# A change to a kernel

A Trainium2 kernel in Tile. Each change is traced through the code before it is run; then its result is given, and at the end why.

## The inputs

From the reference program:

~~~python
D_MODEL = 1024
BATCH = 1
SEQ = 256
DEPTH = 1
GRID_W = 64
CTX_LEN = 256
N_MOD = 6
EPS = 1e-6
HGRN_HEADS = 8
HGRN_DK = 128
HGRN_DV = 128
HGRN_W = HGRN_HEADS * HGRN_DK
HGRN_CHUNK = 64
ATT_HEADS = 8
ATT_KV_HEADS = 2
ATT_GROUPS = ATT_HEADS // ATT_KV_HEADS
HEAD_DIM = 128
ATT_W = ATT_HEADS * HEAD_DIM
KV_W = ATT_KV_HEADS * HEAD_DIM
ROPE_AXIS_DIM = HEAD_DIM // 2
ROPE_THETA = 10000.0
Q_BLOCK = 128
N_BRANCH = 2
N_EXPERTS = 32
TOP_K = 4
D_EXPERT = 1024
SWIGLU_LIMIT = 7.0
SWIGLU_ALPHA = 1.702
IN_SIZES = (HGRN_W, HGRN_W, HGRN_W, HGRN_W, HGRN_W, ATT_W, KV_W, KV_W, D_MODEL, D_MODEL)
IN_COLS = sum(IN_SIZES)
kernel_name = "hybrid_hgrn2_gqa_moe_dit_layer"
_drawn_inputs = setup_inputs
def setup_inputs(seed: int = 0) -> dict:
    key = jax.random.key(seed)
    ks = jax.random.split(key, 24)
    f32 = jnp.float32
    D = D_MODEL
    def nrm(k, shape, scale):
        return jax.random.normal(k, shape, f32) * scale
    return {
        "x": nrm(ks[0], (BATCH, SEQ, D), 1.0),
        "c": nrm(ks[1], (BATCH, D), 1.0),
        "ctx": nrm(ks[2], (BATCH, CTX_LEN, D), 1.0),
        "c_ctx": nrm(ks[3], (D,), 1.0),
        "w_mod": nrm(ks[4], (DEPTH, D, N_MOD * D), 0.5 * D ** -0.5),
        "b_mod": nrm(ks[5], (DEPTH, N_MOD * D), 0.02),
        "norm_g": 1.0 + nrm(ks[6], (DEPTH, 4, D), 0.05),
        "w_in": nrm(ks[7], (DEPTH, D, IN_COLS), D ** -0.5),
        "hgrn_lb": nrm(ks[8], (2, DEPTH + 1, HGRN_W), 0.1) + jnp.arange(DEPTH + 1, dtype=f32)[None, :, None],
        "hgrn_norm_g": 1.0 + nrm(ks[9], (DEPTH, HGRN_DV), 0.05),
        "qk_norm_g": 1.0 + nrm(ks[10], (DEPTH, 2, HEAD_DIM), 0.05),
        "w_branch": nrm(ks[11], (DEPTH, N_BRANCH, HGRN_W, D), HGRN_W ** -0.5),
        "w_out": nrm(ks[12], (DEPTH, D, D), D ** -0.5),
        "router_w": nrm(ks[13], (DEPTH, D, N_EXPERTS), D ** -0.5),
        "router_b": nrm(ks[14], (DEPTH, N_EXPERTS), 0.01),
        "w_up": nrm(ks[15], (DEPTH, N_EXPERTS, D, 2 * D_EXPERT), D ** -0.5),
        "b_up": nrm(ks[16], (DEPTH, N_EXPERTS, 2 * D_EXPERT), 0.02),
        "w_down": nrm(ks[17], (DEPTH, N_EXPERTS, D_EXPERT, D), D_EXPERT ** -0.5),
        "b_down": nrm(ks[18], (DEPTH, N_EXPERTS, D), 0.02),
    }
def setup_inputs(seed=0):
    import zlib
    import numpy as np
    out = dict(_drawn_inputs(seed))
    spreads = {}
    factors = {'qk_norm_g': 4.889, 'router_b': 2.841, 'b_up': 8.0, 'b_down': 8.0}
    for name, (base, spread) in spreads.items():
        noise = np.random.default_rng([zlib.crc32(name.encode()), seed]).standard_normal(out[name].shape)
        drawn = base * np.exp(spread * noise) if base else spread * noise
        out[name] = __import__('jax').numpy.asarray(drawn.astype(out[name].dtype))
    for name, factor in factors.items():
        out[name] = (out[name] * factor).astype(out[name].dtype)
    return out
~~~

## The kernel

This version passes the check below. Parts that the changes do not touch are left out, as marked.

~~~python
import itertools
import numpy as np
import concourse.bass as bass
import concourse.tile as tile
from concourse import bass_utils, mybir
from concourse.bass import ds
from concourse.masks import make_identity
from concourse._compat import with_exitstack
F32 = mybir.dt.float32
F32R = mybir.dt.float32r
BF16 = mybir.dt.bfloat16
I32 = mybir.dt.int32
U8 = mybir.dt.uint8
AF = mybir.ActivationFunctionType
ALU = mybir.AluOpType
AX = mybir.AxisListType
PSUM = bass.MemoryType.PSUM
DRAM = bass.MemoryType.DRAM
P = 128
D = 1024
KT = 8
T = 256
EPS = 1e-6
NE = 32
CAP = 64
NPAIR = NE // 2
def view(ap, dims, offset=0):
    a = ap[:] if not isinstance(ap, bass.AP) else ap
    return bass.AP(a.tensor, a.offset + offset, [a.ap[0]] + [list(d) for d in dims])
@with_exitstack
def hybrid_layer(ctx, tc, x, c, ctx_in, c_ctx, w_mod, b_mod, norm_g, w_in, hgrn_lb, hgrn_norm_g,
# ... lines 32 to 35 left out
    cp = ctx.enter_context(tc.tile_pool(name="cp", bufs=1))
    dp = ctx.enter_context(tc.tile_pool(name="dp", bufs=1, space=DRAM))
    ident = cp.tile([P, P], F32, name="ident")
    make_identity(nc, ident)
    ones = cp.tile([P, P], F32, name="ones")
    dve.memset(ones, 1.0)
    epsc = cp.tile([P, 1], F32, name="epsc")
    dve.memset(epsc, EPS)
    masks = cp.tile([P, 5, 32], U8, name="masks")
    xt = cp.tile([P, 2, D], F32, name="xt")
    mod = cp.tile([P, 2, 48], F32, name="mod")
    bT = cp.tile([P, 48], F32, name="bT")
    gT = cp.tile([P, 32], F32, name="gT")
    csT = cp.tile([P, KT, 32], F32, name="csT")
    lb = cp.tile([P, 2, 8], F32, name="lb")
    omlb = cp.tile([P, 2, 8], F32, name="omlb")
    hg = cp.tile([P, 1], F32, name="hg")
    aff0 = cp.tile([P, 2, 8], F32, name="aff0")
    aff2 = cp.tile([P, 8], F32, name="aff2")
    rw = cp.tile([P, KT, NE], F32, name="rw")
    rbias = cp.tile([P, NE], F32, name="rbias")
    comb = cp.tile([P, 2, NE], F32, name="comb")
    posb = cp.tile([P, 2, NE], F32, name="posb")
    iota = cp.tile([P, CAP], F32, name="iota")
    combT = cp.tile([NE, T], F32, name="combT")
    cnt_i = cp.tile([P, 8], I32, name="cnt_i")
    bu3 = cp.tile([96, 2048], BF16, name="bu3")
    sel3 = cp.tile([96, NE], BF16, name="sel3")
    scr = dp.tile([NE, T], F32, name="scr")
    cscr = dp.tile([NE, 1], I32, name="cscr")
    lp = tc.alloc_tile_pool(name="lp", bufs=1)
    ip = tc.alloc_tile_pool(name="ip", bufs=1)
    ps = tc.alloc_tile_pool(name="ps", bufs=1, space=PSUM)
    def mmps(name):
        return ps.tile([P, 512], F32, tag="mm", bufs=4, name=name)
    def hgps(name):
        return ps.tile([P, 512], F32, tag="hg", bufs=2, name=name)
    def trps(name):
        return ps.tile([P, 512], F32, tag="tr", bufs=2, name=name)
    def raw_tile(name):
        return ip.tile([P, 2048], F32, tag="raw", bufs=3, name=name)
    ac = tc.alloc_tile_pool(name="ac", bufs=1, side="right")
    xp = tc.alloc_tile_pool(name="xp", bufs=1, side="right")
    crow = xp.tile([16, P], F32, name="crow")
    nc.sync.dma_start(crow[0:8], c.rearrange("b (k p) -> (b k) p", p=P))
    nc.sync.dma_start(crow[8:16], c_ctx.rearrange("(k p) -> k p", p=P))
    small = xp.tile([16, P], F32, name="small")
    nc.scalar.dma_start(small, b_mod[:, 0:2048].rearrange("l (k p) -> (l k) p", p=P))
    small_g = xp.tile([8, P], F32, name="small_g")
    nc.scalar.dma_start(small_g, norm_g[:, 0].rearrange("l (k p) -> (l k) p", p=P))
    small_2 = xp.tile([28, 256], F32, name="small_2")
    nc.scalar.dma_start(small_2[0:16], b_mod[:, 2048:6144].rearrange("l (k p) -> (l k) p", p=256))
    nc.scalar.dma_start(small_2[16:28], norm_g[:, 1:4].rearrange("l n (k p) -> (l n k) p", p=256))
    small_l = xp.tile([32, P], F32, name="small_l")
    nc.scalar.dma_start(small_l, hgrn_lb.rearrange("d l (k p) -> (d l k) p", p=P))
    xn = xp.tile([P, 4, D], F32, tag="xn", name="xn")
    xnT = xp.tile([P, KT, 512], F32, name="xnT")
    nc.sync.dma_start(xt, x.rearrange("b (t p) d -> p (b t) d", p=P))
    nc.sync.dma_start(xn[:, 2:4], ctx_in.rearrange("b (t p) d -> p (b t) d", p=P))
    def preload(func, nm):
        d = cp.tile([P, 1], F32, tag="dummy", bufs=2, name="d" + nm)
        tc.keep_in_program_order(act.activation(d, epsc, func))
    preload(AF.Sigmoid, "s0")
    csig = xp.tile([16, P], F32, name="csig")
# ... lines 100 to 114 left out
    lraw = xp.tile([P, 2, 2, 8], F32, name="lraw")
    dve.tensor_copy(lraw, t0[:, 192:224].rearrange("p (d l k) -> p d l k", d=2, l=2))
    def pairs(ap, k):
        return view(ap, [[2, P]], k // 2 * 256 + k % 2)
    def mod_columns(pm, f, rows, dims, start, nm):
        nb = f // P
        mr = lp.tile([P, 512], F32, tag="lt", bufs=2, name="mr" + nm)
        act.copy(mr[:, 0:f], pm[:, 0:f])
        pt = trps("pmt" + nm)
        for b in range(nb):
            src = mr[:, b * P:(b + 1) * P] if start < 16 else pairs(mr[:], b)
            pe.transpose(pt[:, b * P:(b + 1) * P], src, ident)
        for r in range(rows):
            md = [[dims[0], 2], [dims[1], 2], [1, nb]]
            dve.tensor_tensor(view(mod, md, r * 48 + start), view(pt, [[64, 2], [32, 2], [P, nb]], r),
                              view(bT, md, start), op=ALU.add)
    def mod_first(hv):
        pm = trps(f"pm0{hv}")
        wv = w_mod[0, :, 0:2048].rearrange("(q k p) (i f) -> p q k i f", k=2, p=P, i=2)
        for q in range(4):
            if q % 2 == 0:
                wq = lp.tile([P, 2, 2, 2, 512], F32, tag=("oh", "oa")[q // 2], name=f"wm0{hv}{q}")
# ... lines 137 to 143 left out
        mod_columns(pm, 256, 2, (8, 2), 4 * hv, f"0{hv}")
    def mod_steps(ch, acc):
        for k in range(KT):
            wr = raw_tile(f"wm{ch}_{k}")
# ... lines 148 to 159 left out
    def row_bcast(dst, psum, m, g, nm):
        col = lp.tile([P, 8], F32, tag="rbc", name="rbc" + nm)
        dve.tensor_mul(col, m, g)
        for hf in range(2):
            dg = lp.tile([P, 4, P], F32, tag="lt", bufs=2, name=f"rbd{nm}{hf}")
            dve.tensor_tensor(dg, view(ident, [[0, 4], [1, P]]), view(col, [[1, 4], [0, P]], 4 * hf), op=ALU.mult)
            pb = psum(f"rbp{nm}{hf}")
            pe.matmul(pb, ones, dg.rearrange("p a b -> p (a b)"), start=True, stop=True)
            c0 = 0
            for d in dst:
                w = min(d.shape[1], 512)
                for c in range(c0, c0 + d.shape[1], w):
                    if c // 512 == hf:
                        act.copy(d[:, c - c0:c - c0 + w].rearrange("q (j p i) -> q j i p", p=P, i=2),
                                 pb[:, c % 512:c % 512 + w].rearrange("q (j i p) -> q j i p", p=P, i=2))
                c0 += d.shape[1]
    def rstd_of(dst, ssq, n):
        act.activation(dst, ssq, AF.Sqrt, bias=epsc[:, 0:1], scale=1.0 / n)
        dve.reciprocal(dst, dst)
    def slab(src, nm, wr=None):
        wr = raw_tile("w" + nm) if wr is None else wr
        nc.sync.dma_start(wr.rearrange("p (k f) -> p k f", k=KT), src.rearrange("(k p) f -> p k f", p=P))
        def half(hf):
            hl = ip.tile([P, 2, 4, 256], F32R, tag="hl", bufs=2, name=f"hl{nm}{hf}")
            hi, lo = hl[:, 0], hl[:, 1]
            split(hi, lo, wr[:, hf * 1024:(hf + 1) * 1024].rearrange("p (k f) -> p k f", k=4))
            return hi, lo
        return half
    def split(hi, lo, src):
        act.copy(hi, src)
        dve.tensor_sub(lo, src, hi)
    def halves(t):
        return [t[:, 0:4], t[:, 4:8]]
    def mm3(o, a, b, k, opens, closes):
        i = pe.matmul(o, a[0], b[0], start=k == 0 and opens, stop=False)
        if k == 0 and not opens:
            tc.keep_in_program_order(i)
        pe.matmul(o, a[0], b[1], start=False, stop=False)
        pe.matmul(o, a[1], b[0], start=False, stop=k == KT - 1 and closes)
    def chan_major(sl, mh, ml, n, outs, hfs=(0, 1)):
        for hf in hfs:
            hi, lo = sl(hf)
            for cc in range(2):
                for kk in range(4):
                    k = hf * 4 + kk
                    wh, wl = hi[:, kk, cc * P:(cc + 1) * P], lo[:, kk, cc * P:(cc + 1) * P]
                    mm3(outs[cc], (wh, wl), (mh[hf][:, kk, 0:n], ml[hf][:, kk, 0:n]), k,
                        cc == 0 or n == 512, cc == 1 or n == 512)
    def tok_major(sl, mh, ml, tts, outs, hfs=(0, 1), closes=False):
        for hf in hfs:
            hi, lo = sl(hf)
            for i, tt in enumerate(tts):
                for kk in range(4):
                    k = hf * 4 + kk
                    th, tl = mh[hf][:, kk, tt * P:(tt + 1) * P], ml[hf][:, kk, tt * P:(tt + 1) * P]
                    mm3(outs[i], (th, tl), (hi[:, kk], lo[:, kk]), k, i % 2 == 0, i % 2 == 1 or closes)
    ssq = xp.tile([P, 4], F32, name="ssq")
    rs0 = xp.tile([P, 4], F32, name="rs0")
    for tt in range(4):
# ... lines 219 to 224 left out
        for tt in range(4):
            pe.transpose(pt[:, tt * P:(tt + 1) * P], xn[:, tt, k * P:(k + 1) * P], ident)
        act.copy(xnT[:, k], pt)
    uhl = [ip.tile([P, 2, 4, 512], F32R, tag="u", bufs=2, name=n) for n in ("uh", "ul")]
    uh, ul = [[t[:, hv] for hv in range(2)] for t in uhl]
    wi = w_in[0]
    def modulated(hv):
        ks_ = slice(4 * hv, 4 * hv + 4)
        for r in range(2):
            dve.scalar_tensor_tensor(aff0[:, r, ks_], mod[:, r, 8 + 4 * hv:12 + 4 * hv], 1.0, gT[:, ks_],
                                     op0=ALU.add, op1=ALU.mult)
        for k in range(4 * hv, 4 * hv + 4):
            for r in range(2):
                sl = xnT[:, k, r * 256:(r + 1) * 256]
                act.activation(sl, sl, AF.Identity, bias=mod[:, r, k:k + 1], scale=aff0[:, r, k:k + 1])
            dve.tensor_copy(uh[hv][:, k % 4], xnT[:, k])
            dve.tensor_sub(ul[hv][:, k % 4], xnT[:, k], uh[hv][:, k % 4])
    def part(sl, hf):
        hl = sl(hf)
        return lambda h: hl if h == hf else sl(h)
    def both(sl):
        hl = [sl(hf) for hf in range(2)]
        return lambda h: hl[h]
# ... lines 248 to 251 left out
    sl_i = slab(wi[:, 1024:1280], "i0", xp.tile([P, 4, D], F32, tag="xn", name="wi0").rearrange("p a b -> p (a b)")[:, 0:2048])
# ... lines 253 to 265 left out
    ropec = xp.tile([P, 2, P], F32, name="ropec")
    ropes = xp.tile([P, 2, P], F32, name="ropes")
    nc.sync.dma_start(ropec, rope_c.rearrange("(t p) d -> p t d", p=P))
    nc.sync.dma_start(ropes, rope_s.rearrange("(t p) d -> p t d", p=P))
    qkg = ac.tile([P, 2, P], F32, name="qkg")
    nc.sync.dma_start(qkg, qk_norm_g.rearrange("l a d -> (l a) d").partition_broadcast(P))
    rcs = []
    for i in range(2):
        cg = ac.tile([P, 2, P], F32, name=f"cg{i}")
        sg_ = ac.tile([P, 2, P], F32, name=f"sgr{i}")
# ... lines 276 to 283 left out
    lmax = xp.tile([P, 2, 8], F32, name="lmax")
# ... lines 285 to 287 left out
    lexp = xp.tile([P, 2, 2, 8], F32, name="lexp")
# ... lines 289 to 293 left out
    mrow = xp.tile([P, 32], I32, name="mrow")
    pool.iota(mrow, [[1, 32]], base=0, channel_multiplier=0)
    mcol = xp.tile([P, 32], I32, name="mcol")
# ... lines 297 to 299 left out
    mrf = xp.tile([P, 32], F32, name="mrf")
    dve.tensor_copy(mrf, mrow)
    mge = xp.tile([P, 2, 32], F32, name="mge")
# ... lines 303 to 306 left out
    ioti = xp.tile([P, CAP], I32, name="ioti")
# ... lines 308 to 310 left out
    mod1 = mod_steps(1, lp.tile([P, 2048], F32, tag="yh", name="macc1"))
    ohb = lp.tile([P, 2, KT, T], F32R, tag="oh", name="ohb")
    ohh, ohl = ohb[:, 0], ohb[:, 1]
    hp_ = tc.alloc_tile_pool(name="hp", bufs=1, side="right", reuse_waits="tile")
    L = 2 * T
    def hgrn_pair(pr_, qT, gsl, fl3, fc, vt):
        kek = lp.tile([P, 4096], F32, tag="oa", name=f"ke{pr_}")
# ... lines 318 to 343 left out
        st = hp_.tile([P, 4, P], F32, tag="st", name=f"st{pr_}")
        act.activation(st.rearrange("p a b -> p (a b)"), pst, AF.Copy, scale=-1.0)
        ks = hp_.tile([P, 2, L], F32, tag="ks", name=f"ks{pr_}")
        dve.tensor_scalar(ks, fl3[:, 0:2], -1.0, 1.0, op0=ALU.mult, op1=ALU.add)
        kd = hp_.tile([P, L], F32, tag="kd", name=f"kd{pr_}")
        dve.tensor_add(kd, ks[:, 0], ks[:, 1])
        qp = hp_.tile([P, 2, L], F32, tag="qp", name=f"qp{pr_}")
        dve.tensor_tensor(qp, view(qT, [[0, 2], [1, L]]), fl3[:, 1:3], op=ALU.mult)
        am = hp_.tile([P, 2, 2, T], F32, tag="am", name=f"am{pr_}")
        ad = hp_.tile([P, 4, 32], F32, tag="ad", name=f"ad{pr_}")
        pd = hgps(f"pd{pr_}")
        for tt in range(4):
# ... lines 356 to 360 left out
        for l in range(8):
# ... lines 362 to 403 left out
            if l < 7:
                tn = hp_.tile([P, 3, nb], F32, tag=f"tn{l}", name=f"tn{pr_}_{l}")
# ... lines 406 to 420 left out
        rs = ks[:, 1]
# ... lines 422 to 428 left out
    def up_bias(q):
        cs = slice(q * 512, (q + 1) * 512)
        bf_ = lp.tile([P, 512], F32, tag="lt", bufs=2, name=f"bf{q}")[0:NE]
        nc.scalar.dma_start(bf_, b_up[0, :, cs])
        for i in range(3):
            dve.tensor_copy(bu3[32 * i:32 * i + 32, cs], bf_)
            if i < 2:
                dve.tensor_sub(bf_, bf_, bu3[32 * i:32 * i + 32, cs])
    for pr_ in range(4):
        c0 = pr_ * 256
        for _ in range((0, 1, 1, 1)[pr_]):
            next(mod1)
        fl3 = hp_.tile([P, 3, L], F32, tag="fl3", name=f"fl3_{pr_}")
        fc = hp_.tile([P, 2, L], F32, tag="fc", name=f"fc_{pr_}")
        for d in range(2):
# ... lines 444 to 449 left out
            for cc in range(2):
                h = 2 * pr_ + cc
                sg = hp_.tile([P, 512], F32, tag="sg", bufs=2, name=f"sg{h}{d}")
# ... lines 453 to 458 left out
        for _ in range((0, 1, 1, 0)[pr_]):
# ... lines 460 to 466 left out
        vt = hp_.tile([P, 4, 256], F32, tag="vt", bufs=2, name=f"vt{pr_}")
# ... lines 468 to 470 left out
        for _ in range((0, 1, 1, 1)[pr_]):
# ... lines 472 to 474 left out
        qT = hp_.tile([P, 2, T], F32, tag="qT", name=f"qT{pr_}")
        act.copy(qT.rearrange("p a b -> p (a b)"), pq)
        sl = slab(wi[:, 4096 + c0:4096 + c0 + 256], f"g{pr_}")
        pg = mmps(f"pg{pr_}")
        chan_major(sl, uh, ul, T, [pg[:, 0:T], pg[:, T:512]])
        gsl = hp_.tile([P, 2, T], F32, tag="gsl", name=f"gsl{pr_}")
# ... lines 481 to 484 left out
    vah = ac.tile([P, 4, 256], F32R, name="vah")
    val = ac.tile([P, 4, 256], F32R, name="val")
    khT = ac.tile([P, 2, 512], F32R, name="khT")
    klT = ac.tile([P, 2, 512], F32R, name="klT")
    kss = ac.tile([P, 4, 2], F32, name="kss")
    qss = ac.tile([P, 2, 8], F32, name="qss")
    junk = ac.tile([P, P], F32, name="junk")
    def rope(dst, src, tab, tt, tmp):
        cg, sg_ = tab
        n = dst.shape[1]
        dve.tensor_tensor(dst, src, view(cg, [[0, n], [1, P]], tt * P), op=ALU.mult)
        for b in range(2):
            sb = src.rearrange("p n (a b f) -> p n a b f", a=2, b=2)
            tb = tmp.rearrange("p n (a b f) -> p n a b f", a=2, b=2)
            s5 = sg_.rearrange("p t (a b f) -> p t a b f", a=2, b=2)
            f0 = s5[:, tt, :, b]
            f0 = bass.AP(f0.tensor, f0.offset, [f0.ap[0], [0, n], f0.ap[1], f0.ap[2]])
            dve.tensor_tensor(tb[:, :, :, b], sb[:, :, :, 1 - b], f0, op=ALU.mult)
        dve.tensor_add(dst, dst, tmp)
# ... lines 504 to 506 left out
    for tt in range(4):
# ... lines 508 to 511 left out
        kr = ac.tile([P, 2, P], F32, tag="kr", bufs=2, name=f"kr{tt}")
        if tt < 2:
            tmp = ac.tile([P, 2, P], F32, tag="rtmp", bufs=1, name=f"ktmp{tt}")
# ... lines 515 to 530 left out
    oab = lp.tile([P, 2, KT, T], F32R, tag="oa", name="oab")
    oah, oal = oab[:, 0], oab[:, 1]
    for j in range(4):
# ... lines 534 to 536 left out
        for tt in range(2):
# ... lines 538 to 540 left out
            qr = ac.tile([P, 2, P], F32, tag="kr", bufs=2, name=f"qr{j}{tt}")
            tmp = ac.tile([P, 2, P], F32, tag="rtmp", bufs=1, name=f"qtmp{j}{tt}")
# ... lines 543 to 549 left out
    qrs = ac.tile([P, 2, 8], F32, name="qrs")
# ... lines 551 to 553 left out
    at = tc.alloc_tile_pool(name="at", bufs=1, side="right", reuse_waits="tile")
    mod2 = mod_steps(2, at.tile([P, 2048], F32, name="macc2"))
    def attn_head(h):
        g = h // 4
        ph = at.tile([P, 4, T], F32R, tag="ph", bufs=2, name=f"ph{h}")
        pl_ = at.tile([P, 4, T], F32R, tag="pl", bufs=2, name=f"plo{h}")
        for tt in range(2):
# ... lines 561 to 565 left out
            mx = at.tile([P, 4], F32, tag="mx", bufs=4, name=f"mx{h}{tt}")
            dve.reduce_max(mx[:, 0:1], pss, axis=AX.X)
            dve.tensor_scalar(mx[:, 1:2], mx[:, 0:1], qrs[:, tt, h:h + 1], -1.0, op0=ALU.mult, op1=ALU.mult)
            pr = at.tile([P, 512], F32, tag="pr", bufs=3, name=f"pr{h}{tt}")
# ... lines 570 to 583 left out
    yh = lp.tile([P, KT, T], F32, tag="yh", name="yh")
    def branch(br, j):
        sl = slab(wi[:, 6656 + br * 1024 + j * 256:6656 + br * 1024 + (j + 1) * 256], f"ga{br}{j}")
        pg = mmps(f"pga{br}{j}")
        chan_major(sl, uh, ul, T, [pg[:, 0:T], pg[:, T:512]])
        sg = lp.tile([P, 512], F32, tag="lt", bufs=2, name=f"sgm{br}{j}")
# ... lines 590 to 604 left out
        for _ in range((0, 0, 1, 1, 1, 1, 2, 2)[h]):
# ... lines 606 to 608 left out
    yTb = lp.tile([P, 2, KT, T], F32R, tag="oh", name="yTb")
# ... lines 610 to 615 left out
    mp = tc.alloc_tile_pool(name="mp", bufs=1, side="right", reuse_waits="tile")
    g1row = lp.tile([P, 2048], F32, tag="yh", name="g1row")
# ... lines 618 to 624 left out
    dve.tensor_tensor(rw, rw, view(aff2, [[1, KT], [0, NE]]), op=ALU.mult)
    lx = mp.tile([P, 2, NE], F32, name="lx")
    for tt in range(2):
        plx = hgps(f"plx{tt}")[:, 0:NE]
        for hf in range(2):
# ... lines 630 to 632 left out
            xq = lp.tile([P, 512], F32, tag="lt", bufs=2, name=f"xq{tt}{hf}")
# ... lines 634 to 638 left out
    tri = mp.tile([P, P], BF16, name="tri")
    onesb = mp.tile([P, P], BF16, name="onesb")
# ... lines 641 to 643 left out
    yg = mp.tile([P, 2, D], F32, tag="wd", name="yg")
    ssy = mp.tile([P, 2, 4], F32, name="ssy")
    ssx = mp.tile([P, 2, 2], F32, name="ssx")
    rsy = mp.tile([P, 2], F32, name="rsy")
    rsx = mp.tile([P, 2], F32, name="rsx")
    ply = [hgps(f"ply{tt}")[:, 0:NE] for tt in range(2)]
    for j in range(4):
# ... lines 651 to 660 left out
        cs = slice(j * 256, (j + 1) * 256)
        for tt in range(2):
# ... lines 663 to 666 left out
        for tt in range(2):
            for k in range(2):
                pe.transpose(pt[:, (2 * tt + k) * P:(2 * tt + k + 1) * P], pairs(yg[:, tt], 2 * j + k), ident)
        yq = lp.tile([P, 512], F32, tag="lt", bufs=2, name=f"yq{j}")
        dve.tensor_copy(yq[:, 0:256], pt[:, 0:256])
        act.copy(yq[:, 256:512], pt[:, 256:512])
        for tt in range(2):
# ... lines 674 to 677 left out
    lg = mp.tile([P, 2, NE], F32, name="lg")
    l2 = mp.tile([P, 2, NE], F32, name="l2")
    sel = mp.tile([P, 2, NE], BF16, name="sel")
    nsel = mp.tile([P, 2, NE], F32, name="nsel")
    nmx = mp.tile([P, 2, 4], F32, name="nmx")
    m8s = [mp.tile([P, 8], F32, tag="m8", bufs=2, name=f"m8{tt}") for tt in range(2)]
    for tt in range(2):
        dve.reduce_sum(rsy[:, tt:tt + 1], ssy[:, tt], axis=AX.X)
        rstd_of(rsy[:, tt:tt + 1], rsy[:, tt:tt + 1], D)
        for hf in range(2):
# ... lines 688 to 710 left out
    cntf = mp.tile([P, NE], F32, name="cntf")
    act.copy(cntf, ppos[:, 2 * NE:3 * NE])
    ps.release()
    ps = tc.alloc_tile_pool(name="ps2", bufs=1, space=PSUM, reuse_waits="tile")
    def misc(name):
        return ps.tile([P, 512], F32, tag="ms", bufs=2, name=name)
    def matmul(*args, **kw):
        tc.keep_in_program_order(pe.matmul(*args, **kw))
    def transpose(*args):
        tc.keep_in_program_order(pe.transpose(*args))
    acc = [[ps.tile([P, 512], F32, tag=f"acc{tt}{n}", name=f"acc{tt}{n}") for n in range(2)] for tt in range(2)]
    state = {}
    def combine_weights():
        for tt in range(2):
            act.activation(lg[:, tt], lg[:, tt], AF.Exp, bias=nmx[:, tt, 0:1])
            dve.tensor_mul(lg[:, tt], lg[:, tt], sel[:, tt])
            dve.reduce_sum(nmx[:, tt, 1:2], lg[:, tt], axis=AX.X)
            dve.reciprocal(nmx[:, tt, 2:3], nmx[:, tt, 1:2])
            dve.tensor_scalar(comb[:, tt], lg[:, tt], nmx[:, tt, 2:3], None, op0=ALU.mult)
        comr = nsel
        dve.tensor_scalar(comr, posb, float(CAP), None, op0=ALU.is_ge)
        dve.tensor_mul(comr, comr, comb)
        pct = misc("pct")
        for tt in range(2):
            transpose(pct[0:NE, tt * P:(tt + 1) * P], comb[:, tt], ident)
            transpose(pct[0:NE, T + tt * P:T + (tt + 1) * P], comr[:, tt], ident)
        dve.tensor_copy(combT, pct[0:NE, 0:T])
        combrT = mp.tile([NE, T], F32, tag="cw", bufs=3, name="combrT")
        dve.tensor_copy(combrT, pct[0:NE, T:2 * T])
        nc.gpsimd.dma_start(scr, combrT)
        cnti = mp.tile([P, NE], I32, name="cnti")
        dve.tensor_copy(cnti, cntf)
        nc.gpsimd.dma_start(cscr.rearrange("e o -> o e"), cnti[0:1])
        cm8 = mp.tile([P, 8], F32, name="cm8")
        dve.max(cm8, cntf)
        dve.tensor_copy(cnt_i, cm8)
        state["most"] = nc.values_load(cnt_i[0:1, 0:1], min_val=0, max_val=T)
        for tt in range(2):
            for n in range(2):
                matmul(acc[tt][n], combT[:, tt * P:(tt + 1) * P], bd[n], start=True, stop=False)
    up_slots = itertools.cycle([(mp, "wu", 3)] * 3 + [(ip, "u", 2)] * 2 + [(lp, "oa", 1), (lp, "oh", 1)])
    dn_slots = itertools.cycle([(ip, "raw", 3)] * 3 + [(ip, "hl", 2)] * 2 + [(mp, "wd", 1)])
    parts = [(0, 512), (512, 256), (768, 256)]
    def up_piece(e, j):
        pl, tag, n = next(up_slots)
        wt = pl.tile([P, 4096], F32, tag=tag, bufs=n, name=f"wu{e}_{j}")
        nc.sync.dma_start(wt, w_up[0, e, j * 256:(j + 1) * 256].rearrange("(p i) f -> p (i f)", i=2))
        return wt.rearrange("p (i f) -> p i f", i=2)
    def down_piece(e, q):
        pl, tag, n = next(dn_slots)
        wt = pl.tile([P, 2048], F32, tag=tag, bufs=n, name=f"wd{e}_{q}")
        nc.sync.dma_start(wt, w_down[0, e, q * 256:(q + 1) * 256].rearrange("(p i) f -> p (i f)", i=2))
        return wt.rearrange("p (i f) -> p i f", i=2)
    def part_piece(e, c0, w, q0, nq):
        pl, tag, n = next(dn_slots)
        wt = pl.tile([P, 2048], F32, tag=tag, bufs=n, name=f"wl{c0}_{q0}").rearrange("p (q i f) -> p q i f", q=nq, i=2)
        for q in range(nq):
            nc.sync.dma_start(wt[:, q], w_down[0, e, (q0 + q) * 256:(q0 + q + 1) * 256, c0:c0 + w]
                              .rearrange("(p i) f -> p i f", i=2))
        return wt
    def gather(g):
        oh = mp.tile([P, 2, 4, CAP], F32, tag="oh", bufs=1, name=f"oh{g}")
        for tt in range(2):
            dve.tensor_tensor(oh[:, tt], view(iota, [[0, 4], [1, CAP]]),
                              view(posb, [[1, 4], [0, CAP]], tt * NE + 4 * g), op=ALU.is_equal)
            act.activation(oh[:, tt], oh[:, tt], AF.Copy, scale=rsx[:, tt:tt + 1])
        xe = lp.tile([P, KT, 4 * CAP], F32, tag="yh", name=f"xe{g}")
        def part(k):
            pg = misc(f"pgx{g}{k}")[:, 0:4 * CAP]
            for tt in range(2):
                matmul(pg, pairs(xt[:, tt], k), oh[:, tt].rearrange("p e s -> p (e s)"), start=tt == 0, stop=tt == 1)
            if k % 2 == 0:
                act.activation(xe[:, k], pg, AF.Identity, bias=mod[:, 0, 24 + k:25 + k], scale=aff2[:, k:k + 1])
            else:
                dve.tensor_scalar(xe[:, k], pg, aff2[:, k:k + 1], mod[:, 0, 24 + k:25 + k], op0=ALU.mult, op1=ALU.add)
        return xe, part
    def scatter_weights(e):
        ow = mp.tile([P, 2, 2, CAP], F32, tag="ow", bufs=2, name=f"ow{e}")
        pt = misc(f"pcw{e}")
        for tt in range(2):
            dve.tensor_scalar(ow[:, tt], view(iota, [[0, 2], [1, CAP]]), posb[:, tt, e:e + 1], comb[:, tt, e:e + 1],
                              op0=ALU.is_equal, op1=ALU.mult)
            transpose(pt[:, tt * P:(tt + 1) * P], ow[:, tt].rearrange("p e s -> p (e s)"), ident)
        cw = mp.tile([P, T], F32, tag="cw", bufs=3, name=f"cw{e}")
        act.copy(cw, pt[:, 0:T])
        return cw
    def swiglu(glu_ps, lin_ps, gl, sg):
        dve.tensor_scalar(gl, glu_ps, 7.0, None, op0=ALU.min)
        act.activation(sg, gl, AF.Sigmoid, scale=1.702)
        dve.tensor_mul(gl, gl, sg)
        dve.tensor_scalar(sg, lin_ps, -7.0, 7.0, op0=ALU.max, op1=ALU.min)
        dve.scalar_tensor_tensor(gl, sg, 1.0, gl, op0=ALU.add, op1=ALU.mult)
        return gl
    def up(e, xe, part=None):
        el = e % 4
        pu = [ps.tile([P, 512], F32, tag=f"up{i}", name=f"pu{e}_{i}") for i in range(2)]
        bl = view(sel3, [[0, CAP]], e)
        for i in range(2):
            for hf in range(2):
                matmul(pu[i][hf * CAP:(hf + 1) * CAP], bl,
                          bu3[:, i * 1024 + hf * 512:i * 1024 + (hf + 1) * 512], start=True, stop=False)
        for k in range(KT):
            if k % 2 == 0:
                wt = up_piece(e, k // 2)
            if part and k + 2 < KT:
                part(k + 2)
            lhs = xe[:, k, el * CAP:(el + 1) * CAP]
            for i in range(2):
                for hf in range(2):
                    matmul(pu[i][hf * CAP:(hf + 1) * CAP], lhs,
                              wt[:, k % 2, i * 1024 + hf * 512:i * 1024 + (hf + 1) * 512],
                              start=False, stop=k == KT - 1)
        a, sg = [lp.tile([P, 512], F32, tag="lt", bufs=2, name=f"{n}{e}") for n in ("gl", "sg")]
        nh = 2 if e == NE - 1 else 1
        for hf in range(nh):
            cs = slice(hf * 512 // nh, (hf + 1) * 512 // nh)
            swiglu(pu[0][:, cs], pu[1][:, cs], a[:, cs], sg[:, cs])
        return a
    def transposed(e, a):
        pt = misc(f"pat{e}")
        for b in range(4):
            transpose(pt[:, b * P:(b + 1) * P], pairs(a[:], b), ident)
        aT = mp.tile([P, 4, P], F32, tag="aT", bufs=2, name=f"aT{e}")
        act.copy(aT.rearrange("p a b -> p (a b)"), pt)
        return aT
    def down(e, aT):
        py = misc(f"py{e}")
        for q in range(4):
            wt = down_piece(e, q)
            for i in range(2):
                k = 2 * q + i
                for n in range(2):
                    matmul(py[n * CAP:(n + 1) * CAP], aT[:, k % 4, (k // 4) * CAP:(k // 4 + 1) * CAP],
                              wt[:, i, n * 512:(n + 1) * 512], start=k == 0, stop=k == KT - 1)
        ysb = mp.tile([P, 512], F32, tag="ysb", bufs=2, name=f"ysb{e}")
        act.copy(ysb, py)
        return ysb
    def scatter(cw, ysb):
        for tt in range(2):
            for n in range(2):
                r = slice(n * CAP, (n + 1) * CAP)
                matmul(acc[tt][n], cw[r, tt * P:(tt + 1) * P], ysb[r], start=False, stop=False)
    bd = [mp.tile([P, 512], F32, tag="ysb", bufs=2, name=f"bd{n}")[0:NE] for n in range(2)]
    for n in range(2):
        nc.gpsimd.dma_start(bd[n], b_down[0, :, n * 512:(n + 1) * 512])
    xe, part = gather(0)
    part(0)
    part(1)
    act_of, sums = {}, []
    def second(e):
        aT, cw = transposed(e, act_of.pop(e)), scatter_weights(e)
        if sums:
            scatter(*sums.pop())
        sums.append((cw, down(e, aT)))
    for e in range(NE - 1):
        act_of[e] = up(e, xe, part if e == 0 else None)
        if e == 0:
            combine_weights()
        else:
            second(e - 1)
        if e % 4 == 3:
            xe, part = gather(e // 4 + 1)
            for k in range(KT):
                part(k)
    second(NE - 2)
    scatter(*sums.pop())
    with tc.If(state["most"] > CAP):
        xf = mp.tile([P, 2, D], F32, tag="wd", bufs=1, name="xf")
        for tt in range(2):
            dve.tensor_scalar(xf[:, tt], xt[:, tt], rsx[:, tt:tt + 1], None, op0=ALU.mult)
        tTf = ip.tile([P, KT, T], F32, tag="hl", bufs=2, name="tTf")
# ... lines 882 to 887 left out
        with tc.For_i(0, NE, 1) as ev:
            ci = mp.tile([1, 1], I32, tag="ci", name="ci")
            nc.gpsimd.dma_start(ci, cscr[ds(ev, 1)])
            load = nc.values_load(ci, min_val=0, max_val=T)
            with tc.If(load > CAP):
                cr = mp.tile([P, 2], F32, tag="cr", name="cr")
                nc.gpsimd.dma_start(cr, scr[ds(ev, 1)].rearrange("e (t p) -> p (e t)", p=P))
                aTf = mp.tile([P, KT, T], F32, tag="wd", bufs=1, name="aTf")
                def piece(src, nm):
                    wt = ip.tile([P, 2048], F32, tag="raw", bufs=3, name=nm).rearrange("p (k f) -> p k f", k=KT)
                    for j in range(4):
                        nc.gpsimd.dma_start(wt[:, 2 * j:2 * j + 2],
                                            src[:, j * 256:(j + 1) * 256].rearrange("e (p i) f -> p (e i) f", i=2))
                    return wt
                for s in range(4):
                    bb = lp.tile([P, 512], F32, tag="lt", bufs=2, name=f"fbb{s}")
# ... lines 904 to 909 left out
                    for tt in range(2):
                        hb = lp.tile([P, 512], F32, tag="lt", bufs=2, name=f"fh{s}{tt}")
                        for i in range(2):
                            pu = ps.tile([P, 512], F32, tag=f"up{i}", name=f"fpu{s}{tt}{i}")[:, 0:256]
# ... lines 914 to 917 left out
                        gf = [mp.tile([P, T], F32, tag="ow", bufs=2, name=f"f{n}{s}{tt}") for n in ("gl", "sg")]
# ... lines 919 to 924 left out
                for s in range(4):
                    cs = slice(s * 256, (s + 1) * 256)
                    wt = piece(w_down[0, ds(ev, 1), :, cs], f"fwd{s}")
                    for tt in range(2):
# ... lines 929 to 931 left out
                        fy = lp.tile([P, 512], F32, tag="lt", bufs=2, name=f"fy{s}{tt}")
# ... lines 933 to 936 left out
    e = NE - 1
    g3 = [mp.tile([P, 512], F32, tag=t, bufs=n, name="g3" + t) for t, n in (("oh", 1), ("aT", 2))]
    row_bcast(g3, misc, mod[:, 0, 40:48], gT[:, 24:32], "b")
    aT = transposed(e, up(e, xe))
    cw = scatter_weights(e)
    preload(AF.Sqrt, "sq1")
    jk = lp.tile([P, 512], F32, tag="lt", bufs=2, name="jk")
    fs = mp.tile([P, 2, len(parts)], F32, name="fs")
    rsf = mp.tile([P, 2], F32, name="rsf")
    og = lp.tile([P, 2, D], F32, tag="yh", name="og")
    for n, (c0, w) in enumerate(parts):
        cs, bs = slice(c0, c0 + w), slice(c0 % 512, c0 % 512 + w)
        py = misc(f"py{e}_{n}")[:, 0:w]
        nq = 1024 // w
        wt = [part_piece(e, c0, w, q0, nq) for q0 in range(0, 4, nq)]
# ... lines 952 to 956 left out
        ysb = mp.tile([P, 512], F32, tag="ysb", bufs=2, name=f"ysb{e}_{n}")[:, 0:w]
        dve.tensor_copy(ysb, py)
        for tt in range(2):
# ... lines 960 to 965 left out
    for n, (c0, w) in enumerate([(0, 256), (256, 384), (640, 384)]):
        for tt in range(2):
# ... lines 968 to 975 left out
_INS = ["x", "c", "ctx", "c_ctx", "w_mod", "b_mod", "norm_g", "w_in", "hgrn_lb", "hgrn_norm_g", "qk_norm_g",
        "w_branch", "w_out", "router_w", "router_b", "w_up", "b_up", "w_down", "b_down"]
def _rope_tables():
    pos = np.arange(T)
    inv = (np.float32(10000.0) ** (-np.arange(0, 64, 2, dtype=np.float32) / np.float32(64))).astype(np.float32)
    cs, sn = [], []
    for axis in (pos // 64, pos % 64):
        ang = axis.astype(np.float32)[:, None] * inv[None, :]
        co, si = np.cos(ang), np.sin(ang)
        cs += [co, co]
        sn += [-si, si]
    return np.concatenate(cs, 1).astype(np.float32), np.concatenate(sn, 1).astype(np.float32)
def kernel(**inputs):
# ... lines 989 to 992 left out
    rc, rs = _rope_tables()
    named += [("rope_c", rc), ("rope_s", rs)]
    for name, a in named:
        arrays[f"in_{name}_dram"] = a
        args.append(nc.dram_tensor(f"in_{name}_dram", a.shape, mybir.dt.from_np(a.dtype), kind="ExternalInput").ap())
    args.append(nc.dram_tensor("out_0_dram", (1, T, D), F32, kind="ExternalOutput").ap())
# ... lines 999 to 1003 left out
~~~

## The check

Each version is built for the chip and then run in the instruction-level simulator with its race detector on. The run must end, and the outputs must be finite and agree with the reference within bounds. A version can fail by a data race, a semaphore race, a deadlock, NaN or inf, wrong values, a read of memory that it has not written, or a refusal by the build. The simulator fills memory that was never written with NaN and refuses most reads of bytes that still belong to an earlier tile. Tile gives a tile its slot at its first write; tiles of one tag take their slots in the order in which the code first writes them, while other ready work may be reordered; a deadlock over slots is found when the kernel is built. The race detector takes semaphore waits and drains, with what follows from them, as order. Queue order serves between TensorE's matmuls and transposes, except in the row-tile case below; on another engine it does not order a compute instruction's write after an earlier compute instruction's read, whatever the distance. It also counts as data races, when nothing orders them, two engines on one PSUM bank and 32-partition quadrant, reads included; two matmuls from different row tiles of one tiling mode into one bank and quadrant; and two Pool instructions in which different Q7 cores both read or both write the same 16 partitions, the cores being counted from each operand's start partition. Most reads of SBUF or PSUM bytes last written under another tensor's name are refused, padding included.

## Change 1, to the kernel above

~~~diff
--- before.py
+++ after.py
@@ -57,7 +57,7 @@
     comb = cp.tile([P, 2, NE], F32, name="comb")
     posb = cp.tile([P, 2, NE], F32, name="posb")
     iota = cp.tile([P, CAP], F32, name="iota")
-    combT = cp.tile([NE, T], F32, name="combT")
+    combT = cp.tile([P, T], F32, name="combT")
     cnt_i = cp.tile([P, 8], I32, name="cnt_i")
     bu3 = cp.tile([96, 2048], BF16, name="bu3")
     sel3 = cp.tile([96, NE], BF16, name="sel3")
@@ -157,11 +157,11 @@
             pe.matmul(pm[32 * j:32 * j + 32], ones[:, 0:32], acc[:, j * 512:(j + 1) * 512], start=True, stop=True)
         mod_columns(pm, 512, 1, (8, 4), 16 * ch, str(ch))
         yield
-    def row_bcast(dst, psum, m, g, nm):
+    def row_bcast(dst, psum, m, g, nm, dgs=None):
         col = lp.tile([P, 8], F32, tag="rbc", name="rbc" + nm)
         dve.tensor_mul(col, m, g)
         for hf in range(2):
-            dg = lp.tile([P, 4, P], F32, tag="lt", bufs=2, name=f"rbd{nm}{hf}")
+            dg = lp.tile([P, 4, P], F32, tag="lt", bufs=2, name=f"rbd{nm}{hf}") if dgs is None else dgs[hf]
             dve.tensor_tensor(dg, view(ident, [[0, 4], [1, P]]), view(col, [[1, 4], [0, P]], 4 * hf), op=ALU.mult)
             pb = psum(f"rbp{nm}{hf}")
             pe.matmul(pb, ones, dg.rearrange("p a b -> p (a b)"), start=True, stop=True)
@@ -718,56 +718,85 @@
         tc.keep_in_program_order(pe.matmul(*args, **kw))
     def transpose(*args):
         tc.keep_in_program_order(pe.transpose(*args))
-    acc = [[ps.tile([P, 512], F32, tag=f"acc{tt}{n}", name=f"acc{tt}{n}") for n in range(2)] for tt in range(2)]
-    state = {}
-    def combine_weights():
+    def upps(e):
+        return [ps.tile([P, 512], F32, tag=f"up{i}", name=f"pu{e}_{i}") for i in range(2)]
+    def softmax():
         for tt in range(2):
             act.activation(lg[:, tt], lg[:, tt], AF.Exp, bias=nmx[:, tt, 0:1])
             dve.tensor_mul(lg[:, tt], lg[:, tt], sel[:, tt])
             dve.reduce_sum(nmx[:, tt, 1:2], lg[:, tt], axis=AX.X)
             dve.reciprocal(nmx[:, tt, 2:3], nmx[:, tt, 1:2])
             dve.tensor_scalar(comb[:, tt], lg[:, tt], nmx[:, tt, 2:3], None, op0=ALU.mult)
+        cm8 = mp.tile([P, 8], F32, name="cm8")
+        dve.max(cm8, cntf)
+        dve.tensor_copy(cnt_i, cm8)
+    def combine_weights(bd):
         comr = nsel
         dve.tensor_scalar(comr, posb, float(CAP), None, op0=ALU.is_ge)
         dve.tensor_mul(comr, comr, comb)
+        combr = mp.tile([P, 2, P], F32, tag="ow", bufs=2, name="combr")
+        dve.tensor_copy(combr.rearrange("p t (r e) -> p t r e", r=4), view(comb, [[NE, 2], [0, 4], [1, NE]]))
         pct = misc("pct")
         for tt in range(2):
-            transpose(pct[0:NE, tt * P:(tt + 1) * P], comb[:, tt], ident)
+            transpose(pct[:, tt * P:(tt + 1) * P], combr[:, tt], ident)
             transpose(pct[0:NE, T + tt * P:T + (tt + 1) * P], comr[:, tt], ident)
-        dve.tensor_copy(combT, pct[0:NE, 0:T])
-        combrT = mp.tile([NE, T], F32, tag="cw", bufs=3, name="combrT")
+        dve.tensor_copy(combT, pct[:, 0:T])
+        combrT = mp.tile([NE, T], F32, tag="ow", bufs=2, name="combrT")
         dve.tensor_copy(combrT, pct[0:NE, T:2 * T])
         nc.gpsimd.dma_start(scr, combrT)
         cnti = mp.tile([P, NE], I32, name="cnti")
         dve.tensor_copy(cnti, cntf)
         nc.gpsimd.dma_start(cscr.rearrange("e o -> o e"), cnti[0:1])
-        cm8 = mp.tile([P, 8], F32, name="cm8")
-        dve.max(cm8, cntf)
-        dve.tensor_copy(cnt_i, cm8)
-        state["most"] = nc.values_load(cnt_i[0:1, 0:1], min_val=0, max_val=T)
-        for tt in range(2):
-            for n in range(2):
-                matmul(acc[tt][n], combT[:, tt * P:(tt + 1) * P], bd[n], start=True, stop=False)
-    up_slots = itertools.cycle([(mp, "wu", 3)] * 3 + [(ip, "u", 2)] * 2 + [(lp, "oa", 1), (lp, "oh", 1)])
-    dn_slots = itertools.cycle([(ip, "raw", 3)] * 3 + [(ip, "hl", 2)] * 2 + [(mp, "wd", 1)])
+        for tt in range(2):
+            for r in range(4):
+                rs = slice(NE * r, NE * r + NE)
+                matmul(acc[tt][r // 2][:, r % 2 * 256:r % 2 * 256 + 256], combT[rs, tt * P:(tt + 1) * P], bd[rs],
+                       start=False, stop=False, tile_position=(NE * r, 0))
     parts = [(0, 512), (512, 256), (768, 256)]
+    MID = 15
+    class Ring:
+        def __init__(self, slots, pieces):
+            self.slots, self.pieces, self.n = itertools.cycle(slots), pieces, len(slots)
+            self.sent, self.got, self.limit = {}, 0, len(pieces)
+        def send(self):
+            if len(self.sent) + self.got < self.limit:
+                i = len(self.sent) + self.got
+                self.sent[i] = self.pieces[i](*next(self.slots))
+        def fill(self, n):
+            for _ in range(n):
+                self.send()
+        def take(self):
+            return self.sent[self.got]
+        def done(self):
+            del self.sent[self.got]
+            self.got += 1
+            self.send()
     def up_piece(e, j):
-        pl, tag, n = next(up_slots)
-        wt = pl.tile([P, 4096], F32, tag=tag, bufs=n, name=f"wu{e}_{j}")
-        nc.sync.dma_start(wt, w_up[0, e, j * 256:(j + 1) * 256].rearrange("(p i) f -> p (i f)", i=2))
-        return wt.rearrange("p (i f) -> p i f", i=2)
+        def send(pl, tag, n):
+            wt = pl.tile([P, 4096], F32, tag=tag, bufs=n, name=f"wu{e}_{j}")
+            nc.sync.dma_start(wt, w_up[0, e, j * 256:(j + 1) * 256].rearrange("(p i) f -> p (i f)", i=2))
+            return wt.rearrange("p (i f) -> p i f", i=2)
+        return send
     def down_piece(e, q):
-        pl, tag, n = next(dn_slots)
-        wt = pl.tile([P, 2048], F32, tag=tag, bufs=n, name=f"wd{e}_{q}")
-        nc.sync.dma_start(wt, w_down[0, e, q * 256:(q + 1) * 256].rearrange("(p i) f -> p (i f)", i=2))
-        return wt.rearrange("p (i f) -> p i f", i=2)
+        def send(pl, tag, n):
+            wt = pl.tile([P, 2048], F32, tag=tag, bufs=n, name=f"wd{e}_{q}")
+            nc.sync.dma_start(wt, w_down[0, e, q * 256:(q + 1) * 256].rearrange("(p i) f -> p (i f)", i=2))
+            return wt.rearrange("p (i f) -> p i f", i=2)
+        return send
     def part_piece(e, c0, w, q0, nq):
-        pl, tag, n = next(dn_slots)
-        wt = pl.tile([P, 2048], F32, tag=tag, bufs=n, name=f"wl{c0}_{q0}").rearrange("p (q i f) -> p q i f", q=nq, i=2)
-        for q in range(nq):
-            nc.sync.dma_start(wt[:, q], w_down[0, e, (q0 + q) * 256:(q0 + q + 1) * 256, c0:c0 + w]
-                              .rearrange("(p i) f -> p i f", i=2))
-        return wt
+        def send(pl, tag, n):
+            wt = pl.tile([P, 2048], F32, tag=tag, bufs=n, name=f"wl{c0}_{q0}").rearrange("p (q i f) -> p q i f", q=nq, i=2)
+            for q in range(nq):
+                nc.sync.dma_start(wt[:, q], w_down[0, e, (q0 + q) * 256:(q0 + q + 1) * 256, c0:c0 + w]
+                                  .rearrange("(p i) f -> p i f", i=2))
+            return wt
+        return send
+    ups = Ring([(mp, "wu", 3)] * 3 + [(ip, "u", 2)] * 2 + [(lp, "oa", 1), (lp, "oh", 1)],
+               [up_piece(e, j) for e in range(NE) for j in range(4)])
+    downs = Ring([(ip, "raw", 3)] * 3 + [(ip, "hl", 2)] * 2 + [(mp, "wd", 1)],
+                 [down_piece(e, q) for e in range(NE - 1) for q in range(4)]
+                 + [part_piece(NE - 1, c0, w, q0, 1024 // w) for c0, w in parts for q0 in range(0, 4, 1024 // w)])
+    downs.limit = 4 * (MID + 1)
     def gather(g):
         oh = mp.tile([P, 2, 4, CAP], F32, tag="oh", bufs=1, name=f"oh{g}")
         for tt in range(2):
@@ -775,15 +804,18 @@
                               view(posb, [[1, 4], [0, CAP]], tt * NE + 4 * g), op=ALU.is_equal)
             act.activation(oh[:, tt], oh[:, tt], AF.Copy, scale=rsx[:, tt:tt + 1])
         xe = lp.tile([P, KT, 4 * CAP], F32, tag="yh", name=f"xe{g}")
-        def part(k):
-            pg = misc(f"pgx{g}{k}")[:, 0:4 * CAP]
+        def part(k, pg, e0, n):
+            cs = slice(e0 * CAP, (e0 + n) * CAP)
             for tt in range(2):
-                matmul(pg, pairs(xt[:, tt], k), oh[:, tt].rearrange("p e s -> p (e s)"), start=tt == 0, stop=tt == 1)
+                matmul(pg, pairs(xt[:, tt], k), oh[:, tt, e0:e0 + n].rearrange("p e s -> p (e s)"), start=tt == 0, stop=tt == 1)
             if k % 2 == 0:
-                act.activation(xe[:, k], pg, AF.Identity, bias=mod[:, 0, 24 + k:25 + k], scale=aff2[:, k:k + 1])
+                act.activation(xe[:, k, cs], pg, AF.Identity, bias=mod[:, 0, 24 + k:25 + k], scale=aff2[:, k:k + 1])
             else:
-                dve.tensor_scalar(xe[:, k], pg, aff2[:, k:k + 1], mod[:, 0, 24 + k:25 + k], op0=ALU.mult, op1=ALU.add)
+                dve.tensor_scalar(xe[:, k, cs], pg, aff2[:, k:k + 1], mod[:, 0, 24 + k:25 + k], op0=ALU.mult, op1=ALU.add)
         return xe, part
+    def gather_rest(part, g, e0):
+        for k in range(KT):
+            part(k, misc(f"pgx{g}{k}")[:, 0:(4 - e0) * CAP], e0, 4 - e0)
     def scatter_weights(e):
         ow = mp.tile([P, 2, 2, CAP], F32, tag="ow", bufs=2, name=f"ow{e}")
         pt = misc(f"pcw{e}")
@@ -801,25 +833,26 @@
         dve.tensor_scalar(sg, lin_ps, -7.0, 7.0, op0=ALU.max, op1=ALU.min)
         dve.scalar_tensor_tensor(gl, sg, 1.0, gl, op0=ALU.add, op1=ALU.mult)
         return gl
-    def up(e, xe, part=None):
-        el = e % 4
-        pu = [ps.tile([P, 512], F32, tag=f"up{i}", name=f"pu{e}_{i}") for i in range(2)]
-        bl = view(sel3, [[0, CAP]], e)
+    def up_bias_of(e):
+        pu, bl = upps(e), view(sel3, [[0, CAP]], e)
         for i in range(2):
             for hf in range(2):
                 matmul(pu[i][hf * CAP:(hf + 1) * CAP], bl,
-                          bu3[:, i * 1024 + hf * 512:i * 1024 + (hf + 1) * 512], start=True, stop=False)
+                       bu3[:, i * 1024 + hf * 512:i * 1024 + (hf + 1) * 512], start=True, stop=False)
+        return pu
+    def up(e, xe, pu=None):
+        el = e % 4
+        pu = up_bias_of(e) if pu is None else pu
         for k in range(KT):
-            if k % 2 == 0:
-                wt = up_piece(e, k // 2)
-            if part and k + 2 < KT:
-                part(k + 2)
+            wt = ups.take()
             lhs = xe[:, k, el * CAP:(el + 1) * CAP]
             for i in range(2):
                 for hf in range(2):
                     matmul(pu[i][hf * CAP:(hf + 1) * CAP], lhs,
-                              wt[:, k % 2, i * 1024 + hf * 512:i * 1024 + (hf + 1) * 512],
-                              start=False, stop=k == KT - 1)
+                           wt[:, k % 2, i * 1024 + hf * 512:i * 1024 + (hf + 1) * 512],
+                           start=False, stop=k == KT - 1)
+            if k % 2 == 1:
+                ups.done()
         a, sg = [lp.tile([P, 512], F32, tag="lt", bufs=2, name=f"{n}{e}") for n in ("gl", "sg")]
         nh = 2 if e == NE - 1 else 1
         for hf in range(nh):
@@ -836,45 +869,59 @@
     def down(e, aT):
         py = misc(f"py{e}")
         for q in range(4):
-            wt = down_piece(e, q)
+            wt = downs.take()
             for i in range(2):
                 k = 2 * q + i
                 for n in range(2):
                     matmul(py[n * CAP:(n + 1) * CAP], aT[:, k % 4, (k // 4) * CAP:(k // 4 + 1) * CAP],
                               wt[:, i, n * 512:(n + 1) * 512], start=k == 0, stop=k == KT - 1)
+            downs.done()
         ysb = mp.tile([P, 512], F32, tag="ysb", bufs=2, name=f"ysb{e}")
         act.copy(ysb, py)
         return ysb
-    def scatter(cw, ysb):
+    def scatter(e, cw, ysb):
         for tt in range(2):
             for n in range(2):
                 r = slice(n * CAP, (n + 1) * CAP)
-                matmul(acc[tt][n], cw[r, tt * P:(tt + 1) * P], ysb[r], start=False, stop=False)
-    bd = [mp.tile([P, 512], F32, tag="ysb", bufs=2, name=f"bd{n}")[0:NE] for n in range(2)]
-    for n in range(2):
-        nc.gpsimd.dma_start(bd[n], b_down[0, :, n * 512:(n + 1) * 512])
+                matmul(acc[tt][n], cw[r, tt * P:(tt + 1) * P], ysb[r], start=e == 0, stop=False)
+    ups.fill(4)
+    downs.fill(4)
+    ups.fill(ups.n - 4)
+    downs.fill(downs.n - 4)
+    pu = up_bias_of(0)
     xe, part = gather(0)
-    part(0)
-    part(1)
+    for k in range(KT):
+        if k % 2 == 0:
+            pg = ps.tile([P, 512], F32, tag=f"acc{k // 4}{k // 2 % 2}", name=f"pgf{k}")
+        part(k, pg[:, (k % 2) * CAP:(k % 2 + 1) * CAP], 0, 1)
+    acc = [[ps.tile([P, 512], F32, tag=f"acc{tt}{n}", name=f"acc{tt}{n}") for n in range(2)] for tt in range(2)]
     act_of, sums = {}, []
     def second(e):
         aT, cw = transposed(e, act_of.pop(e)), scatter_weights(e)
         if sums:
             scatter(*sums.pop())
-        sums.append((cw, down(e, aT)))
-    for e in range(NE - 1):
-        act_of[e] = up(e, xe, part if e == 0 else None)
+        sums.append((e, cw, down(e, aT)))
+    for e in range(MID + 1):
+        act_of[e] = up(e, xe, pu if e == 0 else None)
         if e == 0:
-            combine_weights()
-        else:
+            softmax()
+            gather_rest(part, 0, 1)
+            second(0)
+        elif e > 1:
             second(e - 1)
-        if e % 4 == 3:
+        if e == 5:
+            bd = mp.tile([P, 256], F32, tag="cw", bufs=3, name="bd")
+            for r in range(4):
+                nc.gpsimd.dma_start(bd[NE * r:NE * r + NE], b_down[0, :, r * 256:(r + 1) * 256])
+        if e == 6:
+            combine_weights(bd)
+        if e % 4 == 3 and e < MID:
             xe, part = gather(e // 4 + 1)
-            for k in range(KT):
-                part(k)
-    second(NE - 2)
+            gather_rest(part, e // 4 + 1, 0)
+    second(MID)
     scatter(*sums.pop())
-    with tc.If(state["most"] > CAP):
+    most = nc.values_load(cnt_i[0:1, 0:1], min_val=0, max_val=T)
+    with tc.If(most > CAP):
         xf = mp.tile([P, 2, D], F32, tag="wd", bufs=1, name="xf")
         for tt in range(2):
             dve.tensor_scalar(xf[:, tt], xt[:, tt], rsx[:, tt:tt + 1], None, op0=ALU.mult)
@@ -934,11 +981,24 @@
                         dve.tensor_scalar(fy[:, 256:384], ident, cr[:, tt:tt + 1], None, op0=ALU.mult)
                         pe.matmul(acc[tt][s // 2][:, s % 2 * 256:s % 2 * 256 + 256], fy[:, 256:384], fy[:, 0:256],
                                   start=False, stop=False)
+    downs.limit = len(downs.pieces)
+    downs.fill(downs.n)
+    for e in range(MID + 1, NE):
+        if e % 4 == 0:
+            xe, part = gather(e // 4)
+            gather_rest(part, e // 4, 0)
+        act_of[e] = up(e, xe)
+        if e == NE - 2:
+            pl, tag, n = next(ups.slots)
+            g3t = pl.tile([P, 4096], F32, tag=tag, bufs=n, name="g3t")
+            g3 = [g3t[:, 0:512], g3t[:, 512:1024]]
+            row_bcast(g3, misc, mod[:, 0, 40:48], gT[:, 24:32], "b",
+                      [g3t[:, 512 * i:512 * i + 512].rearrange("p (a b) -> p a b", a=4) for i in (2, 3)])
+        if e > MID + 1:
+            second(e - 1)
     e = NE - 1
-    g3 = [mp.tile([P, 512], F32, tag=t, bufs=n, name="g3" + t) for t, n in (("oh", 1), ("aT", 2))]
-    row_bcast(g3, misc, mod[:, 0, 40:48], gT[:, 24:32], "b")
-    aT = transposed(e, up(e, xe))
-    cw = scatter_weights(e)
+    aT, cw = transposed(e, act_of.pop(e)), scatter_weights(e)
+    scatter(*sums.pop())
     preload(AF.Sqrt, "sq1")
     jk = lp.tile([P, 512], F32, tag="lt", bufs=2, name="jk")
     fs = mp.tile([P, 2, len(parts)], F32, name="fs")
@@ -948,12 +1008,14 @@
         cs, bs = slice(c0, c0 + w), slice(c0 % 512, c0 % 512 + w)
         py = misc(f"py{e}_{n}")[:, 0:w]
         nq = 1024 // w
-        wt = [part_piece(e, c0, w, q0, nq) for q0 in range(0, 4, nq)]
+        wt = [downs.sent[downs.got + i] for i in range(4 // nq)]
         for k in range(4):
             for hf in range(2):
                 q = 2 * hf + k // 2
                 matmul(py[hf * CAP:(hf + 1) * CAP], aT[:, k, hf * CAP:(hf + 1) * CAP], wt[q // nq][:, q % nq, k % 2],
                           start=k == 0, stop=k == 3)
+        for _ in wt:
+            downs.done()
         ysb = mp.tile([P, 512], F32, tag="ysb", bufs=2, name=f"ysb{e}_{n}")[:, 0:w]
         dve.tensor_copy(ysb, py)
         for tt in range(2):
~~~

### Trace

1. Hunks in order.
- `combT` grows to `[P, T]`.
- `row_bcast` takes optional `dgs` in place of "lt" tiles.
- `softmax` is split off with `cm8` and `cnt_i`. `combine_weights(bd)` adds `combr` (tag "ow"), moves `combrT` from "cw" to "ow", and adds the bias by four matmuls per `tt` with `tile_position=(NE * r, 0)` and `start=False`.
- `Ring` prefetches weights: `ups` has 7 slots, `downs` has 6, `downs.limit` is 64.
- `part` takes `pg, e0, n`. `gather_rest` uses "ms" banks.
- `up_bias_of` is split out. `up` and `down` use `take` and `done`.
- `scatter` opens `acc` with `start=e == 0`. `pgf` tiles borrow the `acc` tags. `bd` becomes `[P, 256]` on "cw". The loop stops at `MID`, followed by the `If`.
- Experts 16 to 31 run after the `If`. `g3t` takes an `ups` slot.
- The tail reads `downs.sent`.

2. The bias matmuls, run by hand for `tt = 0`. `rs = slice(32r, 32r + 32)` applies to both `combT` and `bd`, so each matmul contracts over 32 partitions in row tile `32r`.
- r=0: row tile 0, output `acc[0][0][:, 0:256]`.
- r=1: row tile 32, output `acc[0][0][:, 256:512]`.
- r=2: row tile 64, output `acc[0][1][:, 0:256]`.
- r=3: row tile 96, output `acc[0][1][:, 256:512]`.

Each `acc[tt][n]` is `[P, 512]` fp32, one 2 KiB bank. Each output spans 128 partitions, so all four quadrants. The pairs r=0/1 and r=2/3 are therefore consecutive matmuls from different 32-row tiles of one tiling mode into one bank and the same quadrants. The same pairs recur for `tt = 1`.

3. Does anything order r=0 and r=1? The helper `matmul` applies `tc.keep_in_program_order`, which fixes issue order. No other engine touches `acc` between them, and their inputs `combT` and `bd` are complete before r=0, so no data dependency forces a wait on r=0's completion. Tile gives two TensorE instructions queue order only, and the check refuses queue order across row tiles. The Trainium skill, page "PSUM — Partial Sum Buffer", states that different row tiles cannot use one bank at the same time, that software must synchronise them, and that such writes raised the collision error on trn2. Disjoint columns do not help, since the unit is bank and quadrant. The old code used one row tile (`combT[0:32]`, `bd[n]` on partitions 0 to 31) for all four matmuls. In `scatter`, the row tiles `n = 0, 1` go to different banks `acc[tt][0]` and `acc[tt][1]`. The new pairs form a PSUM bank conflict, unconditionally executed at `e == 6`.

4. Legality and values of those matmuls. The Trainium skill, page "TensorE: Matmul & The Clock Gate", requires the tile row to match the operands' start partition at 0, 32, 64 or 96, and the column to match the output's start. Rows are `32r` and the column is 0, which agrees. `combr` holds `comb` four times along the free axis through `[0, 4]`, so `combT` rows `32r + e` are expert `e`. `bd` rows `32r..32r+31` hold columns `256r..256r+255`, and the output column is `512(r // 2) + 256(r % 2) = 256r`. The arithmetic is right.

5. Is `acc` opened before the bias is added? At e=0, `second(0)` finds `sums` empty and appends expert 0. At e=1 nothing is called. At e=2, `second(1)` runs `scatter(0)` with `start=True` on each of four banks, 128 partitions by 512 columns, which sets every bit. The bias at e=6 then accumulates. Each `pgf` tile (k=0, 2, 4, 6 on tags acc00, acc01, acc10, acc11) is read into `xe[:, k, 0:64]` before `up(0)`, so the slots are free by e=2. Within one `pgf` bank, the odd `k` group's `start=True` comes after the even group's two matmuls in program order, and it clears bits, not data.

6. `xe` coverage. The first loop writes columns 0:64 for all k. `gather_rest(part, 0, 1)` writes 64:256 before `up(1)`. It reads `oh`, whose single slot is next taken by `gather(1)` at e=3. Gathers at e=3, 7, 11 serve experts 4 to 15, and those at 16, 20, 24, 28 serve the rest. Every column read has a writer.

7. Tag "cw", 3 slots. The order is cw0 to cw4, then `bd` at e=5, cw5 at e=6, cw6 at e=7. When `bd` is written, only cw4 is unread, since `scatter(3)` ran in `second(4)`. At cw5 the live tiles are cw4, `bd` and cw5, exactly three. cw6 needs one slot: cw4 was scattered in `second(5)` and `bd` was read at the end of e=6. No cycle arises.

8. Tag "ow", 2 slots. `ow` is 1 KiB per partition, `combr` is 2×128×4 = 1 KiB and `combrT` is 1 KiB, so the size stays. `combr` is read by transposes right after its write, and `combrT` by one DMA. `pct[:, 0:T]` is fully written by the two 128-partition transposes, and `pct[0:NE, T:2T]` is the only part of the upper half read. `comr` reuses `nsel`, whose other readers are in omitted lines; they now come even earlier relative to this write.

9. Rings. `ups` piece i uses position `i % 7`, and piece i+7 is sent in `done` after piece i's matmuls, so the tag's slot is released by earlier code. At the `If`, pieces 64 to 70 hold all of "wu", "u", "oa" and "oh". The printed `If` lines use "wd", "hl", "raw", "lt", "ow" and "up" only; lines 882 to 936 are partly left out. `downs` stops at 64 sent and 64 consumed, so "raw", "hl" and "wd" are free for the `If`, and `fill(6)` then sends 64 to 69. The first "wd" piece waits for `yg`, the first "oh" piece for `yTb`; their readers lie before the expert loop and are partly omitted.

10. `g3t`. After `up(30)`, 124 pieces are consumed and all 128 are sent. The next position is `128 % 7 = 2`, tag "wu". Pieces 124 to 127 sit at positions 5, 6, 0, 1, so two "wu" slots are held and the third, piece 121's, is free. Columns 1024:2048 are written as `dg` before the matmul reads them, and columns 0:1024 by the copies.

11. Tail. Down pieces number 124 + 2 + 1 + 1 = 128. `got` is 124 after `second(30)`, and 124 to 127 are already sent. Part 0 takes 2 pieces and the others 1 each. In the second loop, `second(16)` finds `sums` empty, `second(30)` scatters 29, and the final `scatter` handles 30. `cnt_i` is written at e=0, well before `values_load`. The counts agree.

12. Weighing. Slots, indices, coverage and accumulation bits close in steps 4 to 11, and no refusal or slot cycle follows from the printed lines. The fault of step 3 does not depend on the data or on the `If`, and it arises on every schedule unless a wait separates r=0 from r=1, which no printed line provides. The forecast is a data race on the `acc` banks from different row tiles in `combine_weights`.

Verdict before the run: it fails with a data race (chance of passing: 14 in 100).

### Result

The version failed with a data race.

~~~text
PsumBankConflict: PSUM bank conflict (core 0): PE WRITE(acc00_5443) and the earlier PE WRITE(acc00_5443) both use PSUM bank 2, partitions 0-31, and nothing orders them: the earlier instruction is PE instruction #4019 and engine PE is only synchronized with PE instructions through #4018. PSUM collision: two Tensor Engine matmuls from different row tiles (stationary operands at SBUF partitions 0 and 32, tiling mode 32x128) write the same PSUM bank quadrant (partitions 0-127 and 0-127) without ordering. The PE array runs different row tiles of one tiling mode concurrently; on trn2 this is NRT error 1004 (PSUM_COLLISION) at 4 or more fp32 columns per matmul and silently wrong sums at 1-2 columns.
Prior Instruction I-6188 :  PE Matmult wait:S[DVE_49]>=709 out=[dt.float32@acc00_5443_set:[[512, 128], [1, 256]]] in=[dt.float32@bd_6068_set:[[256, 32], [1, 256]], dt.float32@combT_85_set:[[256, 32], [1, 128]]] start_tensor_calc=False stop_tensor_calc=False tile_size=(32, 128) tile_position=(0, 0) 
Current Instruction I-6189 :  PE Matmult wait:S[DMASW2_49]>=16 out=[dt.float32@acc00_5443_set+256:[[512, 128], [1, 256]]] in=[dt.float32@bd_6068_set+8192:[[256, 32], [1, 256]], dt.float32@combT_85_set+8192:[[256, 32], [1, 128]]] start_tensor_calc=False stop_tensor_calc=False tile_size=(32, 128) tile_position=(32, 0) 
~~~

## Why change 1 failed

Another version passed the same check. Against the failing version:

~~~diff
--- before.py
+++ after.py
@@ -748,10 +748,9 @@
         dve.tensor_copy(cnti, cntf)
         nc.gpsimd.dma_start(cscr.rearrange("e o -> o e"), cnti[0:1])
         for tt in range(2):
-            for r in range(4):
-                rs = slice(NE * r, NE * r + NE)
-                matmul(acc[tt][r // 2][:, r % 2 * 256:r % 2 * 256 + 256], combT[rs, tt * P:(tt + 1) * P], bd[rs],
-                       start=False, stop=False, tile_position=(NE * r, 0))
+            for n in range(2):
+                rs = slice(CAP * n, CAP * n + NE)
+                matmul(acc[tt][n], combT[rs, tt * P:(tt + 1) * P], bd[rs], start=False, stop=False)
     parts = [(0, 512), (512, 256), (768, 256)]
     MID = 15
     class Ring:
@@ -910,9 +909,9 @@
         elif e > 1:
             second(e - 1)
         if e == 5:
-            bd = mp.tile([P, 256], F32, tag="cw", bufs=3, name="bd")
-            for r in range(4):
-                nc.gpsimd.dma_start(bd[NE * r:NE * r + NE], b_down[0, :, r * 256:(r + 1) * 256])
+            bd = mp.tile([P, 512], F32, tag="aT", bufs=2, name="bd")
+            for n in range(2):
+                nc.gpsimd.dma_start(bd[CAP * n:CAP * n + NE], b_down[0, :, n * 512:(n + 1) * 512])
         if e == 6:
             combine_weights(bd)
         if e % 4 == 3 and e < MID:
~~~

In `combine_weights`, the loop `for r in range(4)` writes `acc[tt][r // 2][:, r % 2 * 256:r % 2 * 256 + 256]` with `tile_position=(NE * r, 0)`. For `tt = 0`, r=0 (I-6188, row tile 0, columns 0:256) and r=1 (I-6189, row tile 32, offset +256, operands at +8192 = 32×256) both write `acc00`. That tile is one bank, and both outputs span partitions 0-127.

The check's rule, repeated in the message, is that queue order does not order matmuls from different row tiles of one tiling mode into one bank and quadrant. I-6189 waits only on `S[DMASW2_49]`, likely its `bd` load, and `keep_in_program_order` fixes issue order only. PE is synchronized through #4018, while I-6188 is #4019.

The repair issues one 512-column matmul per bank: rows 0:32 into `acc[tt][0]` and rows 64:96 into `acc[tt][1]`. `bd` is reloaded as `[P, 512]` at partitions `CAP * n`, and `combT` rows 64:96 already hold a copy of the 32 experts. The two row tiles now write different banks, as in `scatter`, which is what protects `scatter` in the passing kernel. This cures the fault.

A chip would be harmed (not run): the Trainium skill, page "PSUM — Partial Sum Buffer", reports error 1004 at 4 or more fp32 columns, and these matmuls write 256.

The trace in hindsight. The forecast was right. Step 3 decided it, on the pair r=0/r=1 from step 2, which the message names.

Step 3's "`combT` and `bd` are complete before r=0" is false: I-6189 still carries `wait:S[DMASW2_49]>=16`. That wait is on a DMA, not on I-6188, so the finding holds.

Step 9's list "'wd', 'hl', 'raw', 'lt', 'ow' and 'up' only" is false: the printed `If` lines also allocate tags "ci" and "cr" and write `acc`.

The counts of steps 5 to 11 recount correctly. Steps 8 and 9 rested on left-out lines; the passing version leaves the rings and the "ow" tiles unchanged, which settles those doubts for the simulator. The trace named no second fault.

To carry over. When a change splits a matmul over row tiles through `tile_position` or sliced operand partitions, list the bank and quadrants of each output.
